# A change to a kernel

A Trainium2 kernel in raw Bass. Each change is traced through the code before it is run; then its result is given, and at the end why.

## The inputs

From the reference program:

~~~python
D_MODEL = 1024
BATCH = 1
SEQ = 256
DEPTH = 1
GRID_W = 64
CTX_LEN = 256
N_BRANCH = 3
D_BR = D_MODEL // 2
HY_ORDER = 2
HY_BANDS = 16
HY_POS_DIM = 1 + 2 * HY_BANDS
HY_FILTER_HID = 64
HY_DECAY_SLOW = 3.07
HY_DECAY_FAST = 15.35
FN_GROUPS = 4
FN_GROUP_W = D_BR // FN_GROUPS
ML_HEADS = 4
ML_HD = D_BR // ML_HEADS
ML_CHUNK = 128
ML_FGATE_LO = 3.0
ML_FGATE_HI = 6.0
P_HY = 3 * D_BR
P_FN = D_BR
P_ML = 4 * D_BR
P_MLG = 4 * ML_HEADS
P_GATE = N_BRANCH * D_MODEL
OFF_FN = P_HY
OFF_ML = OFF_FN + P_FN
OFF_MLG = OFF_ML + P_ML
OFF_GATE = OFF_MLG + P_MLG
P_TOT = OFF_GATE + P_GATE
MOE_GROUPS = 4
MOE_PER_GROUP = 4
MOE_EXPERTS = MOE_GROUPS * MOE_PER_GROUP
MOE_TOPK = 2
EXPERT_HID = D_MODEL // 4
EPS = 1e-6
DEPTH_2 = 2
HEAD_DIM = 64
D_MIX = D_MODEL
A_HEADS = (3 * D_MIX) // (8 * HEAD_DIM)
A_WIDTH = A_HEADS * HEAD_DIM
IDX_HEADS = 4
IDX_DIM = HEAD_DIM
DSA_TOPK_MAX = 256
B_HEADS = D_MIX // (4 * HEAD_DIM)
B_QK_DIM = HEAD_DIM // 2
B_WIDTH = B_HEADS * HEAD_DIM
def setup_inputs(seed=0):
    out = dict(first_inputs(seed))
    for name, value in second_inputs(seed + 1).items():
        if name != "x":
            out[name + "_2"] = value
    return out
def setup_inputs(seed=0):
    import zlib
    import numpy as np
    out = dict(_drawn_inputs(seed))
    spreads = {}
    factors = {'norm1_w': 3.059,
     'norm2_w': 5.322,
     'hy_f_freq': 3.845,
     'ml_conv_b': 8.0,
     'ml_norm_w': 5.69,
     'moe_rg_b': 8.0,
     'moe_re_b': 8.0,
     'diff_lambda_2': 3.7,
     'diff_subln_2': 8.0,
     'g_attn_2': 6.464,
     'g_ffn_2': 5.451,
     'g_final_2': 5.578}
    for name, (base, spread) in spreads.items():
        noise = np.random.default_rng([zlib.crc32(name.encode()), seed]).standard_normal(out[name].shape)
        drawn = base * np.exp(spread * noise) if base else spread * noise
        out[name] = __import__('jax').numpy.asarray(drawn.astype(out[name].dtype))
    for name, factor in factors.items():
        out[name] = (out[name] * factor).astype(out[name].dtype)
    return out
~~~

## The kernel

This version passes the check below. Parts that the changes do not touch are left out, as marked.

~~~python
import math
from contextlib import ExitStack
import concourse.bass as bass
import numpy as np
from concourse import mybir
F32 = mybir.dt.float32
I32 = mybir.dt.int32
ALU = mybir.AluOpType
ACT = mybir.ActivationFunctionType
AX = mybir.AxisListType
P = 128
T = 256
NT = T // P
D = 1024
KD = D // P
DBR = D // 2
# ... lines 17 to 27 left out
A_H, B_H, C_H, HD = 6, 4, 6, 64
# ... lines 29 to 37 left out
NS = 3
SLOT = 6144
CONST = {}
# ... lines 41 to 47 left out
NCONST = NTABLE
NEARLY, NFILTER = CONST["cs"][0], CONST["ict"][0]
COLS = [("c", "c", 0, 8), ("c_ctx", "c_ctx", 0, 8), ("c_2", "c_2", 0, 8), ("n1", "norm1_w", 0, 8), ("n2", "norm2_w", 0, 8),
        ("ga0", "g_attn_2", 0, 8), ("ga1", "g_attn_2", 8, 8), ("gf0", "g_ffn_2", 0, 8), ("gf1", "g_ffn_2", 8, 8),
        ("hcb", "hy_conv_b", 0, 12), ("mcb", "ml_conv_b", 0, 8), ("skip", "hy_skip", 0, 8),
        ("ab0", "ada_b", 0, 48), ("ab1", "b_ada_2", 0, 48), ("ab2", "b_ada_2", 48, 48),
        ("bz", "b_in", 0, 24), ("bg", "b_in", GATE0, 24),
        ("hcw", "hy_conv_w", 0, 108), ("mcw", "ml_conv_w", 0, 72)]
# ... lines 56 to 64 left out
def packed_columns(inputs):
    out = np.zeros((P, NCOL), np.float32)
    for name, src, at, n in COLS:
        flat = np.asarray(inputs[src], np.float32).reshape(-1)
        start = at if at >= GATE0 else at * P
        out[:, COL[name]:COL[name] + n] = flat[start:start + n * P].reshape(n, P).T
    gates = np.asarray(inputs["b_in"], np.float32)[0, MLG0:GATE0].reshape(2, 2, NH)
# ... lines 72 to 75 left out
def packed_filter(inputs):
    out = np.zeros((64, NFILT), np.float32)
    out[0:33, 0:64] = np.asarray(inputs["hy_f_w1"])[0]
    out[:, 64:128] = np.asarray(inputs["hy_f_w2"])[0]
    for i, name in enumerate(("hy_f_b1", "hy_f_b2", "hy_f_freq")):
        out[:, 128 + i] = np.asarray(inputs[name])[0]
    t = np.arange(T, dtype=np.float32) / np.float32(T)
    bands = np.linspace(1e-4, 15, 16, dtype=np.float32)
    ang = np.float32(2 * math.pi) * t[:, None] * bands[None, :]
    out[0:33, 131:131 + T] = np.concatenate([t[:, None], np.cos(ang), np.sin(ang)], -1).T
    return out
def packed_gate_columns(inputs):
    out = np.zeros((P, KD, 32), np.float32)
    w = np.asarray(inputs["w_in"], np.float32)[0, :, MLG0:GATE0]
    out[:, :, 0:16] = w.reshape(KD, P, 16).transpose(1, 0, 2)
    return out.reshape(P, KD * 32)
def packed_experts(inputs):
    def blocks(name):
        return np.asarray(inputs[name], np.float32)[0]
    def gate_up(gate, up, lo, hi):
        both = np.stack([gate[..., lo:hi], up[..., lo:hi]], -2)
        return np.ascontiguousarray(both.reshape(both.shape[0], KD, P, 2 * (hi - lo)))
    def down(w):
        return np.ascontiguousarray(w.reshape(w.shape[0], -1, 2, P, D).swapaxes(2, 3)).reshape(w.shape[0], -1, P, 2 * D)
    def grouped(w):
        return w.reshape(G1, 4, D, E1H).swapaxes(1, 2).reshape(G1, D, 4 * E1H)
    g2, u2 = blocks("w_exp_gate_2"), blocks("w_exp_up_2")
    return {"gate_up_1": gate_up(grouped(blocks("moe_w_gate")), grouped(blocks("moe_w_up")), 0, 4 * E1H),
            "down_1": down(blocks("moe_w_down").reshape(G1, 4 * E1H, D)),
# ... lines 105 to 110 stand in the diff
        o, w = CONST[name]
        blob[: a.shape[0], o:o + w] = a.reshape(a.shape[0], w)
    def rows(a):
        return a.reshape(NT, P, -1).transpose(1, 0, 2)
    put("ident", np.eye(P))
    put("ones", np.ones((P, P)))
    put("strips", (np.arange(P)[:, None] % 32 == np.arange(20)).astype(np.float32))
    t = np.arange(T, dtype=np.float32) / np.float32(T)
# ... lines 119 to 132 left out
    sel = np.zeros((P, 2, NH))
# ... lines 134 to 136 left out
    gsel = np.zeros((P, 2, 64))
# ... lines 138 to 142 left out
    put("tneg", -t.reshape(NT, P).T)
    inv = [1.0 / (500000.0 ** (np.arange(0, r, 2, dtype=np.float32) / r)) for r in (16, 8)]
    put("eps", np.full((P, 1), EPS))
    put("quarter", (np.arange(P)[:, None] // 32 == np.arange(4)).astype(np.float32))
    put("inv", np.tile(np.concatenate(inv).astype(np.float32), (P, 1)))
    return blob
G1 = E1 // 4
NA = 12
PASSES = ("q", "k", "kc", "v", "vc", "o", "vh", "x1", "x2", "fn")
IN1_UNIT = {"q": 0, "k": 1, "kc": 1, "v": 2, "vc": 2, "o": 3, "vh": 4, "x1": 5, "x2": 6, "fn": 7}
ROWS = ("v", "vc", "o")
ADA_UNITS = [("ada0", u) for u in range(NA)] + [("ada1", u) for u in range(NA)]
# ... lines 155 to 157 left out
NROW = 2 * NA - 4
SUMMED_AT = 128
C_AT = {"c_ctx": 0, "c": 6, "c_2": 26}
MERGE_ORDER = (2, 1, 0)
QUAD = 4608
def unit_order():
    loads, releases = ADA_UNITS[0:4], ADA_UNITS[0:4]
    for p, name in enumerate(PASSES):
        a, b = ADA_UNITS[4 + 2 * p:6 + 2 * p]
        unit = ("in1", IN1_UNIT[name])
        loads = loads + ([unit] if unit not in loads else []) + [a, b]
        held = [unit] if name not in ("k", "v") else []
        early = 5 + 2 * p not in SUMMED and 5 + 2 * p < LAST_STRIP
        releases = releases + [a] + ([b] + held if early else held + [b])
# ... lines 172 to 177 stand in the diff
ADA_GROUP = {3: 0, 7: 1, NCH - 1: 2}
def half_done(sem, p, half):
    name = PASSES[p]
# ... lines 181 to 183 left out
NCELL, CELL = 9, NS * SLOT // 9
CAP, NB = 96, 3
MOE_WIDTHS = {"moe1": (4 * E1H,), "moe2": (1024, 1024, 768)}
MOE_JOBS = {"moe1": G1, "moe2": E2}
def moe_steps(name):
    return [(j, c, w) for j in range(MOE_JOBS[name]) for c, w in enumerate(MOE_WIDTHS[name])]
def unit_plan():
    plan, n, wide = {}, 0, 0
    used, full, cfull = [0] * NCELL, [0] * NS, [0] * NCELL
    order = {unit: i + 1 for i, unit in enumerate(RELEASES)}
    at, quads = [0] * (NS * SLOT // 512), [0] * 4
    for name, j in LOADS:
        if name in ("merge", "out1"):
            s = wide % NS
            wide, full[s] = wide + 1, full[s] + 1
            span, count = range(12 * s, 12 * s + 12), full[s]
        else:
            s = min(range(4), key=lambda i: at[9 * i])
            quads[s] += 1
            span, count = range(9 * s, 9 * s + 9), quads[s]
        plan.setdefault(name, {})[j] = (s, max(at[i] for i in span), count)
        for i in span:
            at[i] = order[name, j]
    plan = {name: (tuple(units[j] for j in sorted(units)),) for name, units in plan.items()}
    n = len(RELEASES)
    used = [max(at[4 * c:4 * c + 4]) for c in range(NCELL)]
# ... lines 210 to 216 left out
    for name, count, body in STAGES:
        if body:
            steps = moe_steps(name)
            first, at, gu, dn = 3 * (wide % NS), 0, [], []
            for s in range(len(steps) + 1):
                if name == "moe2" and s and (s - 1) % 3 == 0:
                    first, at = (first + KD) % NCELL if s == 1 else first, 0
                if s < len(steps):
                    gu.append([narrow((first + at + k) % NCELL) for k in range(KD)])
                    at += KD
# ... lines 227 to 257 left out
IN1_COLS = (ML0, ML0 + DBR, ML0 + 2 * DBR, ML0 + 3 * DBR, 0, DBR, 2 * DBR, 3 * DBR)
# ... lines 259 to 261 left out
R_EXP, R_SQ, R_H3, R_DEC, R_FT, R_LAM = 6144, 6144, 10240, 3072, 14336, 15104
# ... lines 263 to 266 left out
R_MG, R_MA, R_MT, R_YA, R_HE, R_SE, R_ST, R_YE, R_IOTA, R_MW, R_YB, R_ROW = 0, 2048, 4096, 6144, 8192, 9728, 9920, 10944, 11968, 12096, 12288, 14400
# ... lines 268 to 271 left out
TURN_BANK = {"index": 4, "B": 4, "A0": 2, "A1": 7, "A2": 2, "C0": 2, "C1": 2, "C2": 2}
# ... lines 273 to 285 left out
def build(nc, A, blob_in, out):
    with ExitStack() as ctx:
        def sb(name, shape, dt=F32):
            return ctx.enter_context(nc.sbuf_tensor(name, shape, dt))
        sems = {}
        def sem(name):
            if name not in sems:
                sems[name] = ctx.enter_context(nc.semaphore(name))
            return sems[name]
        ring = sb("ring", [P, NS, SLOT])
        blob = sb("blob", [P, NCONST])
# ... lines 297 to 300 left out
        late = sb("late", [P, 2 * D])
# ... lines 302 to 337 left out
        ps = ctx.enter_context(nc.psum_tensor("ps", [P, 8, 512], F32))
        def const(name, n=P):
            o, w = CONST[name]
            return blob[0:n, o:o + w]
        def const2(name):
            return const(name).rearrange("p (b n) -> p b n", b=NT)
        def region(off, *shape):
            n = int(np.prod(shape))
            v = arena[:, off:off + n]
            if len(shape) == 1:
                return v
            names = "abcd"[:len(shape)]
            return v.rearrange(f"p ({' '.join(names)}) -> p {' '.join(names)}", **dict(zip(names, shape)))
# ... lines 351 to 361 left out
        gi, gf, gm, gB = (late[0:64, 512 * i:512 * (i + 1)] for i in range(4))
# ... lines 363 to 369 left out
        macc = late[:, :].rearrange("p (k n) -> p k n", k=KD)
        sgm = rowv[:, :].rearrange("p (i m n) -> p i m n", i=2, m=2)
        h3 = region(R_H3, NT, 2, 2, DBR)
        srow = region(R_SQ, 2 * DBR)
        xn2 = xn[:, :].rearrange("p (b n) -> p b n", b=NT)
        hTc = late[:, :].rearrange("p (k n) -> p k n", k=KD)
        all_ps = ps[:, :, :].rearrange("p b n -> p (b n)")
        full = [sem(f"slot{s}_full") for s in range(NS)]
        quad_full = [sem(f"quad{s}_full") for s in range(4)]
        quads = ring[:, :, :].rearrange("p s n -> p (s n)").rearrange("p (s n) -> p s n", s=4)
        cell_full = [sem(f"cell{c}_full") for c in range(NCELL)]
        cells = ring[:, :, :].rearrange("p s n -> p (s n)").rearrange("p (c n) -> p c n", c=NCELL)
# ... lines 382 to 388 left out
        one_head = [rowv[:, :].rearrange("p (h n) -> p h n", h=4), late[:, 0:D].rearrange("p (h n) -> p h n", h=4)]
# ... lines 390 to 399 left out
        fetch = [blob[0:CAP, CONST[name][0]:CONST[name][0] + D] for name in ("cs", "ict")]
        block = ctx.enter_context(nc.Block())
        @block.sync
        def _(sp):
            def enter(entry):
                s, free, _ = entry
# ... lines 406 to 415 stand in the diff
                                 w.rearrange("(k p) n -> p k n", p=P)).then_inc(full[s], 16)
                sp.dma_start(ring[:, s, 4096:SLOT].rearrange("p (k n) -> p k n", k=2),
                             wd.rearrange("(k p) n -> p k n", p=P)).then_inc(full[s], 16)
            def straight(name, j):
                if (name, j) in SUMS_BEFORE:
# ... lines 421 to 434 stand in the diff
                    o, w = IN2_COLS[j]
                    columns(s, A["w_in_2"][int(name[-1]), :, o:o + w], w)
                elif name.startswith("out2"):
                    columns(s, A["w_out_2"][int(name[-1]), :, h], 512)
                elif name == "ff":
                    chunk(s, A["w_ff_gate_2"][0, :, c], A["w_ff_up_2"][0, :, c], A["w_ff_down_2"][0, c, :])
                else:
                    gate_and_branch(s, j)
            def gate_and_branch(s, j):
                k, half = MERGE_ORDER[j // 2], j % 2
                src = A["w_in"][0, :, GATE0 + (2 * k + half) * 512:GATE0 + (2 * k + half + 1) * 512]
                dst = ring[:, s, 0:4096].rearrange("p (k n) -> p k n", k=KD)
                for a in (0, 4):
                    sp.dma_start(dst[:, a:a + 4, :],
                                 src[a * P:(a + 4) * P, :].rearrange("(k p) n -> p k n", p=P)).then_inc(full[s], 16)
                sp.dma_start(ring[:, s, 4096:SLOT].rearrange("p (k n) -> p k n", k=NBR),
                             A["w_branch"][0, k, :, half * 512:(half + 1) * 512].rearrange("(k p) n -> p k n", p=P)
                             ).then_inc(full[s], 16)
            for name, j in LOADS:
                straight(name, j)
            done = {}
            def gate_up_cell(name, step, k):
                job, c, width = moe_steps(name)[step]
                cell, free, _, _ = PLAN[name][0][step][k]
                sp.wait_ge(used, free)
                src = {"moe1": "gate_up_1", "moe2": ("gate_up_2", "gate_up_2", "gate_up_last")[c]}[name]
                src = A[src][job, c, k] if src == "gate_up_2" else A[src][job, k]
                sp.dma_start(cells[:, cell, 0:2 * width], src).then_inc(cell_full[cell], 16)
            def down_cell(name, step, m):
                job, c, width = moe_steps(name)[step]
                cell, free, _, _ = PLAN[name][1][step][m]
                sp.wait_ge(used, free)
                src = A["down_1"][job, m] if name == "moe1" else A["down_2"][job, 4 * c + m]
                sp.dma_start(cells[:, cell, :], src).then_inc(cell_full[cell], 16)
# ... lines 469 to 483 left out
            for b in range(NT):
                sp.wait_ge(sem("y_final"), b + 1)
                sp.dma_start(out[0, b * P:(b + 1) * P, :], xn2[:, b, :]).then_inc(sem("stored"), 16)
            sp.wait_ge(sem("stored"), 16 * NT)
        @block.gpsimd
        def _(pool):
            pool.dma_start(region(R_DEC, 2048), A["hy_decay"][0].rearrange("o d c -> (o d c)").partition_broadcast(P)
                           ).then_inc(sem("decay_in"), 16)
            pool.wait_ge(sem("half_mm"), 2)
            pool.dma_start(blob[:, NFILTER:NCONST], blob_in[:, NFILTER:NCONST]).then_inc(sem("rows_in"), 16)
            pool.dma_start(wmlg[:, :, :].rearrange("p k n -> p (k n)"), A["gate_columns"][:, :]).then_inc(sem("rows_in"), 16)
            pool.dma_start(rowv[:, :], A["b_in"][0, ML0 + 2 * DBR:MLG0].partition_broadcast(P)).then_inc(sem("rows_in"), 16)
            pool.dma_start(mlnw[:, :], A["ml_norm_w"][0].partition_broadcast(P)).then_inc(sem("rows_in"), 16)
            pool.dma_start(rb1[:, 0:4], A["moe_rg_b"][0].partition_broadcast(P)).then_inc(sem("rows_in"), 16)
            pool.dma_start(rb1[:, 4:20], A["moe_re_b"][0].partition_broadcast(P)).then_inc(sem("rows_in"), 16)
            pool.dma_start(rw[:, :, 0:4], A["moe_rg_w"][0].rearrange("(k p) n -> p k n", p=P)).then_inc(sem("rows_in"), 16)
            pool.dma_start(rw[:, :, 4:20], A["moe_re_w"][0].rearrange("(k p) n -> p k n", p=P)).then_inc(sem("rows_in"), 16)
            pool.dma_start(subln[:, :, :].rearrange("p a b -> p (a b)"),
                           A["diff_subln_2"].rearrange("a b -> (a b)").partition_broadcast(P)).then_inc(sem("rows_in"), 16)
            pool.dma_start(posi[:, :], A["positions_2"][0].rearrange("(b p) -> p b", p=P), allow_slow_non_contiguous=True).then_inc(sem("rows_in"), 16)
            pool.wait_ge(sem("hy_u"), 3)
            pool.dma_start(lamr[:, :, :, :].rearrange("p a b c -> p (a b c)"),
                           A["diff_lambda_2"].rearrange("a b c -> (a b c)").partition_broadcast(P)).then_inc(sem("rows_in"), 16)
            for name in ("moe1", "moe2"):
                for r0 in range(0, MOE_JOBS[name] * CAP, T):
                    r1 = min(r0 + T, MOE_JOBS[name] * CAP)
                    pool.dma_start(sorted_of[name][r0:r1, :], A["x"][0, 0:r1 - r0, :]).then_inc(sem(f"{name}_sorted"), 16)
            pool.wait_ge(sem("turned"), 6)
            pool.dma_start(late[:, 0:D], A["norm_f_w"].partition_broadcast(P)).then_inc(sem("late_in"), 16)
            pool.dma_start(late[:, D:2 * D], A["g_final_2"].partition_broadcast(P)).then_inc(sem("late_in"), 16)
            pool.wait_ge(sem("router_mm"), 1)
            pool.dma_start(rw[:, :, 0:E2], A["w_router_2"][0].rearrange("(k p) n -> p k n", p=P)).then_inc(sem("rows_in"), 16)
            for i, name in enumerate(("moe1", "moe2")):
                pool.wait_ge(sem("flag"), i + 1)
                over = pool.value_load(flags[P - 1:P, i:i + 1], min_val=0, max_val=1)
                with pool.If(over > 0):
                    pool.drain()
                with pool.Else():
# ... lines 522 to 535 left out
                    for t_ in range(picked[name]):
                        for b in range(NT):
                            dst = region((R_YA, R_YB)[t_], NT, D)[:, b, :]
# ... lines 539 to 541 left out
                pool.drain()
        @block.tensor
        def _(pe):
            mm = nc.tensor.matmul
            def busy(n, bank, at=0):
                for _ in range(n):
                    mm(ps[:, bank, at:at + T], const("ones"), blob[:, 0:T], start=True, stop=True)
# ... lines 549 to 552 left out
            def unit(entry):
                s, _, n = entry
                pe.wait_ge(full[s], DMA3 * n)
# ... lines 556 to 571 left out
            def gate_rows(a):
                pe.wait_ge(sem("diag"), a + 1)
                for g in range(16):
                    last = mm(ps[:, 4 + g // 4, (g % 4) * P:(g % 4 + 1) * P], const("ones"), xn[:, g * P:(g + 1) * P],
                              start=True, stop=True)
                last.then_inc(sem("gaterow_mm"), 1)
            def strip_rows(i):
# ... lines 579 to 584 left out
                pe.wait_ge(quad_full[s], DMA3 * n)
                at, rows = (0, 32) if i < 4 else (C_AT["c" if name == "ada0" else "c_2"] - (i - 4), NROW)
                for r in range(2):
                    for g in range(4):
                        k = 2 * g + r
                        last = mm(ps[32 * g:32 * g + rows, 2, :], cstrip[:, k, at:at + rows], quads[:, s, k * 512:(k + 1) * 512],
                                  start=r == 0 and i <= 4, stop=r == 1 and (i < 4 or i == LAST_STRIP))
                last.then_inc(sem("strip_mm") if i < 4 or i == LAST_STRIP else used, 1)
            def strip_columns(i):
                name, u = ADA_UNITS[i]
                s = PLAN[name][0][u][0]
                if i in SUMMED:
                    pe.wait_ge(sem("ada_sum"), SUMMED.index(i) + 1)
                    pe.wait_ge(sem("mod_in"), 1)
                    w, o, n = const("ones")[:, 0:1], SUMMED_AT + 4 * (i - 4), 1
                elif i < 4:
                    pe.wait_ge(sem("strip_in"), i + 1)
                    w, o, n = const("strips")[:, 0:C_AT["c"] + 1:C_AT["c"]], 8 * i, 2
                elif i == LAST_STRIP:
                    pe.wait_ge(sem("strip_in"), 5)
                    w, o, n = const("strips")[:, 0:NROW], 32, NROW
                else:
                    return
                for m in range(4):
                    if i == LAST_STRIP:
                        dst = ps[:, 3, o + m:o + m + 4 * NROW - 3:4]
                    else:
                        dst = ps[:, 3, o + n * m:o + n * m + n]
                    last = mm_strips(dst, quads[:, s, 4096 + m * P:4096 + (m + 1) * P], w, start=True, stop=True)
                last.then_inc(used, 1)
# ... lines 615 to 620 left out
            mm(ps[0:64, 0, 0:T], fw1, feats, start=True, stop=True).then_inc(sem("filter_mm"), 1)
            pe.wait_ge(sem("ident_in"), 16)
            pe.wait_ge(sem("c_act"), 1)
            strip_rows(0)
# ... lines 625 to 633 stand in the diff
            filter_rows(0, 1, 4)
            strip_rows(2)
            filter_rows(1, 0, 6)
            strip_columns(2)
# ... lines 638 to 645 stand in the diff
                    busy(fill[b], spare)
                    pe.wait_ge(sem("normed"), NT * i + b + 1)
                    for k in range(KD):
                        last = nc.tensor.transpose(ps[:, bank + k // 2, (k % 2) * T + b * P:(k % 2) * T + (b + 1) * P],
# ... lines 650 to 652 left out
            def hT_part(name, k):
                if k % 2 == 0:
                    pe.wait_ge(sem("hT_low" if k < KD // 2 else "hT_high"), 2 * TRS.index(name) + 1 + (k % 4) // 2)
            def rows_by(s, src, bank, n=512, name=None):
                for b in range(NT):
                    for k in range(KD):
                        if b == 0 and name:
                            hT_part(name, k)
# ... lines 661 to 668 stand in the diff
                for half in range(2):
                    if name in ROWS:
                        n_dve += 1
# ... lines 672 to 675 left out
            def bank_free(p, half):
# ... lines 677 to 679 left out
                else:
                    pe.wait_ge(sem("filter_h3"), 4)
            def source(p):
# ... lines 683 to 688 left out
            def piece(p, i):
                s, _, n = entries[IN1_UNIT[PASSES[p]]]
                if i == 0:
                    pe.wait_ge(quad_full[s], DMA3 * n)
                src, half = source(p), i // 2
                if i % 2 == 0:
                    bank_free(p, half)
                if PASSES[p] in ROWS:
                    for k in range(4 * (i % 2), 4 * (i % 2) + 4):
# ... lines 698 to 704 stand in the diff
                    last.then_inc(sem("half_mm"), 1)
                elif i == 3:
                    done_sem(p, last)
            def norm_of_filters():
                pe.wait_ge(sem("hT_low"), 4)
                pe.wait_ge(sem("hT_high"), 4)
                pe.wait_ge(sem("filter_sq"), 1)
                for o in range(2):
                    for g, (b, ri) in enumerate((b, ri) for b in range(NT) for ri in range(2)):
                        last = mm(ps[32 * g:32 * g + 32, 6 + o, :], const("ones")[:, 0:32], sq(b, o, ri), start=True, stop=True)
                last.then_inc(sem("filter_rows_mm"), 1)
            def norm_columns_of_filters():
                pe.wait_ge(sem("filter_rows_in"), 1)
                for c in range(2 * NBR):
                    last = mm_strips(ps[:, 6, c:c + 1], srow[:, c * P:(c + 1) * P], const("strips")[:, 0:1], start=True, stop=True)
                last.then_inc(sem("filter_ssum"), 1)
            def spectrum(i):
# ... lines 722 to 724 left out
                else:
                    pe.wait_ge(sem("kn_in"), 1)
                    pe.wait_ge(sem("spectra_tables_in"), 16)
# ... lines 728 to 732 left out
            def gate_rows_in():
                pe.wait_ge(sem("rows_in"), 16 * N_ROWS_IN)
                for i, src in enumerate((hTc, hT)):
# ... lines 736 to 741 left out
            def gates_apart():
                pe.wait_ge(sem("ml_ready"), 2)
                pe.wait_ge(sem("rows_in"), 16 * N_ROWS_IN)
                for i in range(2):
                    last = mm(ps[0:64, 4 + i, :], const("gsel")[:, 64 * i:64 * i + 64], gate_in, start=True, stop=True)
                last.then_inc(sem("gates_mm"), 1)
            def gate_columns():
# ... lines 749 to 791 left out
            def in_pass(p, between):
# ... lines 793 to 797 left out
                if a == 10:
                    busy(3, 5)
                strip_columns(a)
# ... lines 801 to 805 left out
                strip_columns(a + 1)
                between(3)
            def with_filters(i):
                if i == 1:
                    norm_of_filters()
                elif i == 3:
                    norm_columns_of_filters()
            def with_spectra(first):
                def between(i):
                    if i % 2:
                        spectrum(first + i // 2)
                return between
            def with_gates(i):
                if i == 0:
                    busy(3, 3, T)
                    gates_apart()
                elif i == 3:
                    gate_columns()
                    row_maxima(0)
                    ml_scores(0)
            def with_head(h):
# ... lines 827 to 830 left out
                    else:
                        ml_values(2 * h + i // 2)
                        if i == 3 and h < 3:
                            ml_scores(h + 1)
# ... lines 835 to 842 stand in the diff
            in_pass(2, with_spectra(0))
            in_pass(3, with_spectra(2))
            in_pass(4, nothing)
            gate_rows_in()
# ... lines 847 to 850 left out
            def gates_of(n):
                if n % 2 == 0:
                    unit(merge_entries[n // 2])
                if n >= 2:
                    pe.wait_ge(sem("mg_sig"), n - 1)
                elif n == 0:
# ... lines 857 to 866 left out
            def branch_of(n):
# ... lines 868 to 872 left out
                for i in range(2):
                    m = 2 * (n % 2) + i
                    for c in range(NBR):
                        o = 4096 + c * 512 + m * P
                        last = mm(ps[:, 2 * (n % 2) + 1, i * T:(i + 1) * T], ring[:, s, o:o + P], z[:, y0 + c, :],
# ... lines 878 to 882 left out
            def fnet_columns():
                pe.wait_ge(sem("z_in"), n_act)
                pe.wait_ge(sem("ml_h"), 8)
                for b in range(NT):
                    for g in range(4):
                        last = mm(ps[:, 4 + 2 * b + g // 2, (g % 2) * T:(g % 2 + 1) * T], z[:, ZFN + g, b * P:(b + 1) * P], const("ccsc"),
# ... lines 889 to 997 left out
            def moe_mm(name, i):
# ... lines 999 to 1033 left out
                def gather(j, x0):
# ... lines 1035 to 1037 left out
                    for k in range(KD):
                        dst = ps[:, x0 + k // 4, (k % 4) * CAP:(k % 4 + 1) * CAP]
# ... lines 1040 to 1059 left out
                def small():
                    gather(0, 3)
                    gathered = 1
                    for s in range(len(steps) + 1):
# ... lines 1064 to 1069 left out
                        job, c, width = steps[s] if s < len(steps) else (jobs, 0, 0)
# ... lines 1071 to 1141 left out
                pe.drain()
            def router(name, i):
                for r in range(2):
                    pe.wait_ge(sem("hT_high" if r else "hT_low"), 2 * TRS.index(name) + 2)
# ... lines 1146 to 1160 left out
            for l in range(2):
# ... lines 1162 to 1183 left out
                whole, first, second = range(KD), range(KD // 2), range(KD // 2, KD)
# ... lines 1185 to 1342 left out
                busy(4, 7)
# ... lines 1344 to 1348 left out
                def rows_turned(k):
                    if k in (0, 2, 3, 7):
                        pe.wait_ge(sem("yT"), 4 * l + {0: 1, 2: 2, 3: 3, 7: 4}[k])
                    elif k == 5:
# ... lines 1353 to 1355 left out
                if l == 0:
                    for c, entry in enumerate(PLAN["ff"][0]):
                        s = unit(entry)
                        chunk_mm(s, 2 * c + 2, c == 0, c == NCH - 1, group=ADA_GROUP.get(c))
            pe.wait_ge(sem("rows_in"), 16 * (N_ROWS_IN + 2))
            busy(2, 0)
            router("f1", 1)
            busy(6, 0)
            moe_mm("moe2", 1)
        @block.scalar
        def _(act):
            ac = nc.scalar.activation
            def sqrt_of(i, width, src, dst):
                act.wait_ge(sem("ms"), i)
                ac(dst, src, ACT.Sqrt).then_inc(sem("std"), 1)
            def row_std(src, b, at, scale=1.0):
                ac(region(R_MA, D), src[:, b, :], ACT.Square, scale=scale, accum_out=st[:, at + b:at + b + 1])
                act.drain()
                ac(st[:, at + 2 + b:at + 3 + b], st[:, at + b:at + b + 1], ACT.Sqrt, scale=1.0 / D, bias=const("eps")
                   ).then_inc(sem("row_std"), 1)
            def block_stds(c, again=False):
                ac(warm[:, :], const("ones")[:, 0:1], ACT.Sqrt)
# ... lines 1378 to 1381 left out
                        act.wait_ge(sem("row_scaled"), b + 1)
                        row_std(xn2, b, 8, st[:, 4 + b:5 + b])
            act.dma_start(colv[:, :], A["columns"][:, :]).then_inc(sem("cols_in"), 16)
            act.dma_start(blob[:, 0:NEARLY], blob_in[:, 0:NEARLY]).then_inc(sem("ident_in"), 16)
# ... lines 1386 to 1394 stand in the diff
                    last = ac(dst[:, k, :], ps[:, bank + k // 2, (k % 2) * T:(k % 2 + 1) * T], ACT.Identity,
                              bias=shift[:, k:k + 1], scale=gain[:, k:k + 1])
                    if k % 2:
                        last.then_inc(sem("hT_high"), 1)
            def strip_in(i):
# ... lines 1400 to 1402 left out
                ac(quads[:, s, 4096:4608], ps[:, 2, :], ACT.Copy).then_inc(sem("strip_in"), 1)
            std = st[:, 2:4]
            act.wait_ge(sem("cols_in"), 16)
            act.wait_ge(sem("cstrip_zero"), 1)
# ... lines 1407 to 1412 stand in the diff
            sqrt_of(1, 2, st[:, 0:2], std)
# ... lines 1414 to 1427 stand in the diff
                       "x1": (z[:, 4:8], 4), "x2": (z[:, 8:12], 8), "fn": (z[:, ZFN:ZFN + 4], 12)}
            def z_in(name, half):
                p = PASSES.index(name)
                act.wait_ge(*half_done(sem, p, half))
                dst, b0 = targets[name]
                for m in (2 * half, 2 * half + 1):
                    last = ac(dst[:, m, :], ps[:, half, (m % 2) * T:(m % 2 + 1) * T], ACT.Identity, bias=col("bz", b0 + m))
# ... lines 1435 to 1439 left out
            def ml_exp(j):
                act.wait_ge(sem("ml_w"), j + 1)
                w = xn[:, (j % 2) * 1024:(j % 2 + 1) * 1024]
                ac(w, w, ACT.Exp).then_inc(sem("ml_exp"), 1)
# ... lines 1444 to 1467 left out
            ac(gm, gf, ACT.Abs)
            act.drain()
            ac(gm, gm, ACT.Exp, scale=-1.0)
            act.drain()
            ac(gm, gm, ACT.Ln, bias=1.0).then_inc(sem("function_done"), 1)
            act.wait_ge(sem("ml_cols_mm"), 1)
            ac(en[:, :].rearrange("p (b d h) -> p b d h", b=NT, d=2),
               ps[:, 4, 0:128].rearrange("p (b d x) -> p b d x", b=NT, d=2)[:, :, :, 0:NH], ACT.Exp, scale=-1.0).then_inc(sem("ml_cols"), 1)
            ml_exp(0)
            for h, name in enumerate(("vh", "x1", "x2", "fn")):
# ... lines 1478 to 1514 left out
            ac(lamt[:, 0:4], lamt[:, 0:4], ACT.Exp).then_inc(sem("function_done"), 1)
# ... lines 1516 to 1523 left out
            def moe_silu(name, i):
# ... lines 1525 to 1536 left out
                def small():
                    he_in(0, 3)
                    for s in range(len(steps) + 1):
                        a0, x0 = 3 * (s % 2), 3 * ((s + 1) % 2)
                        if s < len(steps):
                            job, c, width = steps[s]
# ... lines 1543 to 1545 left out
                            for t_ in range(NB):
                                if s:
                                    act.wait_ge(sem(f"{name}_act"), NB * (s - 1) + t_ + 1)
                                ac(sg[:, t_, 0:width // 4], ps[:, a0 + t_, 0:width // 4], ACT.Silu).then_inc(sem(f"{name}_silu"), 1)
# ... lines 1550 to 1590 left out
                act.drain()
# ... lines 1592 to 1601 left out
            ac(rt[:, :, 31:32], rt[:, :, 30:31], ACT.Exp).then_inc(sem("rt_exp"), 1)
            moe_silu("moe1", 0)
            block_stds(1, again=True)
            for l in range(2):
# ... lines 1606 to 1615 left out
                def heads_in(name):
                    i0, i1 = TURNS[name]
                    act.wait_ge(sem("fm_mm"), turned_count(l, name))
                    at = TURN_BANK[name] * 512
                    ac(region(R_FM, NFM * T)[:, i0 * T:i1 * T], all_ps[:, at:at + (i1 - i0) * T], ACT.Copy).then_inc(sem("fm_in"), 1)
# ... lines 1621 to 1628 left out
                def probs_in(j):
# ... lines 1630 to 1632 left out
                    dst, src_ = pt[:, 0:heads * 2 * P], all_ps[:, 3072:3072 + heads * 2 * P]
                    if qb == 0:
                        dst, src_ = (t.rearrange("p (h s n) -> p h s n", s=2, n=P)[:, :, 0, :] for t in (dst, src_))
                    ac(dst, src_, ACT.Copy).then_inc(sem("pt_in"), 1)
# ... lines 1637 to 1706 left out
            ac(rt[:, :, 31:32], rt[:, :, 30:31], ACT.Exp).then_inc(sem("rt_exp"), 1)
# ... lines 1708 to 1710 left out
        def _(dve):
            v = nc.vector
            fence = dve.drain
# ... lines 1714 to 1727 left out
            def ada_sum(name, u):
                s, _, n = PLAN[name][0][u]
                of, ready = (ring, full) if name == "ada2" else (quads, quad_full)
                dve.wait_ge(ready[s], DMA3 * n)
# ... lines 1732 to 1759 left out
            def norm_columns(n, dst, gain, shift, bank=4):
                dve.wait_ge(sem("turned"), 2 * n - 1)
                for k in range(KD // 2):
                    last = v.tensor_scalar(dst[:, k, :], ps[:, bank + k // 2, (k % 2) * T:(k % 2 + 1) * T],
                                           gain[:, k:k + 1], shift[:, k:k + 1], ALU.mult, ALU.add)
                    if k % 2:
                        last.then_inc(sem("hT_low"), 1)
# ... lines 1767 to 1789 left out
                v.tensor_scalar(xn2[:, b, :], x[:, b, :], st[:, 4 + b:5 + b], None, ALU.mult).then_inc(sem("normed"), 1)
            for i, (b, o) in enumerate((b, o) for b in range(NT) for o in range(2)):
                bank = (0, 4, 6, 0)[i]
                dve.wait_ge(sem("filter_mm"), 3 + i)
# ... lines 1794 to 1802 stand in the diff
                fence()
                v.scalar_tensor_tensor(ga[:, 0:8], mod[:, 8:16], 1.0, col(gain, 0, 8), ALU.add, ALU.mult)
                fence()
            def ada_rest(a, gain):
# ... lines 1807 to 1811 left out
            def conv(blocks, j0, w, wcount, bias, acc):
# ... lines 1813 to 1816 left out
                for a, b in enumerate(blocks):
                    v.tensor_copy(acc[:, a], bc(col(bias, b).unsqueeze(2), P, GR, GW))
                fence()
                for dr in (-1, 0, 1):
                    for dc in (-1, 0, 1):
# ... lines 1822 to 1825 left out
                        for a, b in enumerate(blocks):
# ... lines 1827 to 1829 left out
                for a, b in enumerate(blocks):
# ... lines 1831 to 1838 left out
            def v_in(name, b):
                p = PASSES.index(name)
# ... lines 1841 to 1844 left out
            def o_in(b):
                dve.wait_ge(*half_done(sem, PASSES.index("o"), b))
                v.tensor_tensor(og[:, b, :], ps[:, b, :], rowv[:, DBR:2 * DBR], ALU.add).then_inc(sem("vo_in"), 1)
            dve.wait_ge(used, USED["ada0"][3])
            both = ps[:, 3, 0:32].rearrange("p (n i) -> p i n", i=2)
            v.tensor_copy(modc[:, :], both[:, 0, :])
            v.tensor_copy(modn[:, 0:16], both[:, 1, :]).then_inc(sem("mod_in"), 1)
            ada_first(0, "n1")
            v.tensor_tensor(modc[:, :], modc[:, :], col("ab0", 0, 16), ALU.add)
            fence()
# ... lines 1855 to 1860 stand in the diff
                    last = v.tensor_tensor(pq(b, o, 1), h3[:, b, o, 1, :], h3[:, b, o, 0, :], ALU.subtract)
            last.then_inc(sem("filter_pq"), 1)
            dve.wait_ge(sem("ctx_in"), 16)
            norm_rows(2, late[:, :].rearrange("p (b d) -> p b d", b=NT))
# ... lines 1865 to 1985 left out
            dve.wait_ge(used, USED["ada1"][NA - 1])
# ... lines 1987 to 2198 left out
            def moe_act(name, i, between):
# ... lines 2200 to 2238 left out
                def index():
                    if name == "moe1":
                        hot = [msk[:, :, 0:jobs]]
                    else:
                        hot = [rt[:, :, 48:48 + jobs], rt[:, :, 56:56 + jobs]]
                    v.tensor_scalar(w_all[:, 0, 0:jobs], iota[:, 0:jobs], float(CAP), -float(CAP) - 1.0, ALU.mult, ALU.add)
                    fence()
                    v.tensor_tensor(pos[:, :, 0:jobs], slots[:, :, 0:jobs],
                                    bc(w_all[:, 0, 0:jobs].unsqueeze(1), P, NT, jobs), ALU.add)
                    fence()
                    for t_, h in enumerate(hot):
                        for b in range(NT):
                            v.tensor_tensor_reduce(w_all[:, 1, 0:jobs], h[:, b, 0:jobs], pos[:, b, 0:jobs], 1.0, 0.0,
                                                   ALU.mult, ALU.add, rowx[:, 2 * t_ + b:2 * t_ + b + 1])
                            fence()
                    v.tensor_copy(rowj[:, 0:NT * len(hot)], rowx[:, 0:NT * len(hot)])
                    fence()
                    for t_, h in enumerate(hot):
                        for b in range(NT):
                            v.tensor_tensor_reduce(w_all[:, 1, 0:jobs - 1], h[:, b, 0:jobs - 1], pos[:, b, 0:jobs - 1], 1.0, 0.0,
                                                   ALU.mult, ALU.add, rowx[:, 2 * t_ + b:2 * t_ + b + 1])
                            v.tensor_scalar(roww[:, 2 * t_ + b:2 * t_ + b + 1], h[:, b, jobs - 1:jobs], -1.0, 1.0, ALU.mult, ALU.add)
                            fence()
                            if name == "moe2":
                                v.tensor_tensor(roww[:, 2 * t_ + b:2 * t_ + b + 1], roww[:, 2 * t_ + b:2 * t_ + b + 1],
                                                rt[:, b, 35 + t_:36 + t_], ALU.mult)
                    n = NT * len(hot)
                    v.tensor_copy(rowi[:, 0:n], rowx[:, 0:n]).then_inc(sem(f"{name}_index"), 1)
                    fence()
                def small():
                    he_in(0, 3)
                    index()
                    for s in range(len(steps) + 1):
                        a0, x0 = 3 * (s % 2), 3 * ((s + 1) % 2)
                        if s < len(steps):
                            job, c, width = steps[s]
# ... lines 2275 to 2301 left out
                    for b in range(NT):
                        dve.wait_ge(sem(f"{name}_spread"), 2 * b + 2)
                        rest = all_ps[:, b * D:(b + 1) * D]
# ... lines 2305 to 2401 left out
            for l in range(2):
# ... lines 2403 to 2405 left out
                def rotate(units, off, heads, w, half, f):
                    dve.wait_ge(sem("pj_in"), 12 * l + 2 * units)
                    rows = pj[:, :, off:off + heads * w].rearrange("p b (h n) -> p b h n", n=w)
                    x1, x2 = rows[:, :, :, 0:half], rows[:, :, :, half:2 * half]
# ... lines 2410 to 2464 left out
                def mask_scores(j):
# ... lines 2466 to 2471 left out
                    scale = float(32 if br == "B" else HD) ** -0.5
# ... lines 2473 to 2497 left out
                def outputs_in(j):
# ... lines 2499 to 2505 left out
                    dst = xn2[:, qb, c:c + heads * HD].rearrange("p (h n) -> p h n", n=HD)
# ... lines 2507 to 2604 left out
                    dve.wait_ge(used, USED["ff"][NCH - 1])
                    add_gated(1, 0, D, all_ps[:, 2048 + D:4096], 1).then_inc(sem("block_in"), 1)
                    for b in range(NT):
                        block_rows(9 + b, b)
# ... lines 2609 to 2615 stand in the diff
        "g_final_2"]
def kernel(**inputs):
    import concourse.bacc as bacc
    from concourse.bass_utils import run_bass_kernel_spmd
    nc = bacc.Bacc("TRN2", target_bir_lowering=False, num_devices=1)
    arrays, aps = {}, {}
    for name in _INS:
        a = np.ascontiguousarray(inputs[name])
# ... lines 2624 to 2630 stand in the diff
    tables = nc.dram_tensor("in_tables", (P, NTABLE), F32, kind="ExternalInput").ap()
    out = nc.dram_tensor("out_y", (1, T, D), F32, kind="ExternalOutput").ap()
    build(nc, aps, tables, out)
    got = run_bass_kernel_spmd(nc, [arrays], core_ids=[0])
    return got.results[0]["out_y"]
~~~

## The check

Each version is built for the chip and then run in the instruction-level simulator with its race detector on. The run must end, and the outputs must be finite and agree with the reference within bounds. A version can fail by a data race, a semaphore race, a deadlock, NaN or inf, wrong values, a read of memory that it has not written, or a refusal by the build. The simulator fills memory that was never written with NaN and refuses most reads of bytes that still belong to an earlier tile.

## Change 1, to the kernel above

~~~diff
--- before.py
+++ after.py
@@ -105,6 +105,14 @@
             "gate_up_2": np.stack([gate_up(g2, u2, 0, 1024), gate_up(g2, u2, 1024, 2048)], 1),
             "gate_up_last": gate_up(g2, u2, 2048, FF),
             "down_2": down(blocks("w_exp_down_2"))}
+def packed_units(inputs):
+    first, rest, w = (np.asarray(inputs[n], np.float32)[0] for n in ("ada_w", "w_ada_2", "w_in"))
+    source = {"ada0": (first, lambda j: 512 * j), "ada1": (rest, lambda j: 512 * j), "in1": (w, lambda j: IN1_COLS[j])}
+    out = np.zeros((len(QUAD_UNITS), P, KD, 512), np.float32)
+    for i, (name, j) in enumerate(QUAD_UNITS):
+        a, at = source[name]
+        out[i] = a[:, at(j):at(j) + 512].reshape(KD, P, 512).swapaxes(0, 1)
+    return out.reshape(len(QUAD_UNITS), P, KD * 512)
 def shape_constants():
     blob = np.zeros((P, NTABLE), np.float32)
     def put(name, a):
@@ -172,6 +180,7 @@
     rest = [("merge", j) for j in range(6)] + [("out1", j) for j in range(2)]
     return loads + rest, releases + rest
 LOADS, RELEASES = unit_order()
+QUAD_UNITS = [unit for unit in LOADS if unit[0] in ("ada0", "ada1", "in1")]
 STAGES = ([("moe1", 12 * G1, 1), ("in2_0", 6, 0), ("ada2", 1, 0), ("out2_0", 2, 0)]
           + NCH * [("ada2", 1, 0), ("ff", 1, 0)] + [("in2_1", 6, 0), ("out2_1", 2, 0), ("moe2", 35 * E2, 1)])
 SUMS_BEFORE = {}
@@ -406,10 +415,13 @@
                 if free:
                     sp.wait_ge(used, free)
                 return s
-            def columns(s, src, width, of=ring, ready=full):
-                dst = of[:, s, 0:KD * width].rearrange("p (k n) -> p k n", k=KD)
+            def columns(s, src, width):
+                dst = ring[:, s, 0:KD * width].rearrange("p (k n) -> p k n", k=KD)
                 for a, b in ((0, 3), (3, 6), (6, 8)):
-                    sp.dma_start(dst[:, a:b, :], src[a * P:b * P, :].rearrange("(k p) n -> p k n", p=P)).then_inc(ready[s], 16)
+                    sp.dma_start(dst[:, a:b, :], src[a * P:b * P, :].rearrange("(k p) n -> p k n", p=P)).then_inc(full[s], 16)
+            def quad(s, src):
+                for a, b in ((0, 3), (3, 6), (6, 8)):
+                    sp.dma_start(quads[:, s, a * 512:b * 512], src[:, a * 512:b * 512]).then_inc(quad_full[s], 16)
             def chunk(s, wg, wu, wd):
                 for i, w in enumerate((wg, wu)):
                     sp.dma_start(ring[:, s, i * 2048:(i + 1) * 2048].rearrange("p (k n) -> p k n", k=KD),
@@ -421,14 +433,10 @@
                     sp.wait_ge(sem("ada_sum"), len(SUMMED) + SUMS_BEFORE[name, j])
                 s = enter(PLAN[name][0][j])
                 h, c = slice(j * 512, (j + 1) * 512), slice(j * CH, (j + 1) * CH)
-                if name == "ada0":
-                    columns(s, A["ada_w"][0, :, h], 512, quads, quad_full)
-                elif name == "ada1":
-                    columns(s, A["w_ada_2"][0, :, h], 512, quads, quad_full)
+                if (name, j) in QUAD_UNITS:
+                    quad(s, A["quad_units"][QUAD_UNITS.index((name, j))])
                 elif name == "ada2":
                     columns(s, A["w_ada_2"][1, :, h], 512)
-                elif name == "in1":
-                    columns(s, A["w_in"][0, :, IN1_COLS[j]:IN1_COLS[j] + 512], 512, quads, quad_full)
                 elif name == "out1":
                     columns(s, A["w_out"][0, :, h], 512)
                 elif name.startswith("in2"):
@@ -625,9 +633,9 @@
             pe.wait_ge(sem("filter_h"), 1)
             mm(ps[0:64, 1, 0:T], fw2, fb, start=True, stop=True).then_inc(sem("filter_mm"), 1)
             strip_columns(0)
-            busy(7, 7)
             strip_rows(1)
             strip_columns(1)
+            busy(4, 7)
             pe.wait_ge(sem("filter_h"), 2)
             pe.wait_ge(sem("w3_in"), 16)
             filter_rows(0, 0, 0)
@@ -638,8 +646,6 @@
             pe.wait_ge(sem("filter_h3"), 1)
             filter_rows(1, 1, 0)
             strip_rows(3)
-            strip_columns(3)
-            pe.wait_ge(sem("filter_h3"), 3)
             def turn(name, bank=4, fill=(0, 0), spare=0):
                 i = TRS.index(name)
                 for b in range(NT):
@@ -661,8 +667,10 @@
                         last = mm(ps[:, bank + b, 0:n], src[:, k, b * P:(b + 1) * P], w512(s, k, 0, n, n),
                                   start=k == 0, stop=k == KD - 1)
                 return last
+            pe.wait_ge(sem("filter_h3"), 3)
             turn("x1")
-            busy(3, 2)
+            strip_columns(3)
+            busy(4, 7)
             entries = PLAN["in1"][0]
             taken, mms, n_act, n_dve, n_half = [], [], 0, 0, 0
             for name in PASSES:
@@ -698,7 +706,9 @@
                         last = mm(ps[:, half, :], src[:, k, half * P:(half + 1) * P], quads[:, s, k * 512:(k + 1) * 512],
                                   start=k == 0, stop=k == KD - 1)
                 else:
-                    for k in range(KD):
+                    for k in ((0, 1, 4, 5, 2, 3, 6, 7) if p == i == 0 else range(KD)):
+                        if p == i == 0:
+                            hT_part("x1", k)
                         last = mm(ps[:, half, (i % 2) * T:(i % 2 + 1) * T], quads[:, s, k * 512 + i * P:k * 512 + (i + 1) * P],
                                   src[:, k, :], start=k == 0, stop=k == KD - 1)
                 if i == 1:
@@ -835,8 +845,6 @@
                 return between
             def nothing(i):
                 return None
-            pe.wait_ge(sem("hT_low"), 2)
-            pe.wait_ge(sem("hT_high"), 2)
             in_pass(0, nothing)
             turn("ctx")
             in_pass(1, with_filters)
@@ -1386,9 +1394,6 @@
             act.dma_start(h_flat[0:64, 0:NFILT], A["filter"][:, :]).then_inc(sem("filter_in"), 16)
             act.dma_start(x[:, :, :], A["x"][0].rearrange("(b p) d -> p b d", p=P)).then_inc(sem("x_in"), 16)
             act.dma_start(fw3, A["hy_f_w3"][0]).then_inc(sem("w3_in"), 16)
-            act.dma_start(late[:, :].rearrange("p (b d) -> p b d", b=NT),
-                          A["ctx"][0].rearrange("(b p) d -> p b d", p=P)).then_inc(sem("ctx_in"), 16)
-            act.dma_start(blob[:, NEARLY:NFILTER], blob_in[:, NEARLY:NFILTER]).then_inc(sem("spectra_tables_in"), 16)
             def turned(n, dst, gain, shift, bank=4):
                 act.wait_ge(sem("turned"), 2 * n)
                 for k in range(KD // 2, KD):
@@ -1407,6 +1412,12 @@
             for i, name in enumerate(("c", "c_ctx", "c_2")):
                 ac(cstrip[:, :, C_AT[name]], col("c", 8 * i, 8), ACT.Silu)
             ac(cact[:, :], col("c", 0, 24), ACT.Silu).then_inc(sem("c_act"), 1)
+            act.wait_ge(sem("decay_in"), 16)
+            act.wait_ge(sem("ident_in"), 16)
+            ac(region(R_DEC, 2048), region(R_DEC, 2048), ACT.Abs)
+            act.drain()
+            for b in range(NT):
+                ac(region(R_EXP + 2048 * b, 2048), region(R_DEC, 2048), ACT.Exp, scale=const("tneg")[:, b:b + 1]).then_inc(sem("decay"), 1)
             act.wait_ge(sem("filter_a"), 1)
             ac(fb, fa, ACT.Sin).then_inc(sem("filter_h"), 1)
             strip_in(0)
@@ -1414,14 +1425,11 @@
             act.wait_ge(sem("filter_a"), 2)
             ac(fc, fa, ACT.Sin).then_inc(sem("filter_h"), 1)
             strip_in(1)
-            act.wait_ge(sem("decay_in"), 16)
-            act.wait_ge(sem("ident_in"), 16)
-            ac(region(R_DEC, 2048), region(R_DEC, 2048), ACT.Abs)
-            act.drain()
-            for b in range(NT):
-                ac(region(R_EXP + 2048 * b, 2048), region(R_DEC, 2048), ACT.Exp, scale=const("tneg")[:, b:b + 1]).then_inc(sem("decay"), 1)
             strip_in(2)
+            act.dma_start(late[:, :].rearrange("p (b d) -> p b d", b=NT),
+                          A["ctx"][0].rearrange("(b p) d -> p b d", p=P)).then_inc(sem("ctx_in"), 16)
             strip_in(3)
+            act.dma_start(blob[:, NEARLY:NFILTER], blob_in[:, NEARLY:NFILTER]).then_inc(sem("spectra_tables_in"), 16)
             act.wait_ge(sem("gains"), 1)
             turned(1, hT, ga, mod)
             targets = {"q": (z[:, ZQ:ZQ + 4], 16), "k": (z[:, ZK:ZK + 4], 20), "kc": (kc, 20), "vh": (z[:, 0:4], 0),
@@ -1794,9 +1802,6 @@
                 dve.wait_ge(sem("decay"), b + 1)
                 v.tensor_tensor(h3[:, b, o, :, :].rearrange("p d n -> p (d n)"), ps[:, bank:bank + 2, :].rearrange("p a n -> p (a n)"),
                                 region(R_EXP + 2048 * b + 1024 * o, 1024), ALU.mult).then_inc(sem("filter_h3"), 1)
-            fence()
-            v.memset(h3[0:1, 0, :, 1, :], 0.0)
-            fence()
             def ada_first(a, gain):
                 fence()
                 v.tensor_tensor(mod[:, 0:16], modn[:, 0:16], col(f"ab{a}", 0, 16), ALU.add)
@@ -1855,6 +1860,8 @@
             v.scalar_tensor_tensor(gac[:, :], modc[:, 8:16], 1.0, col("n1", 0, 8), ALU.add, ALU.mult).then_inc(sem("gains"), 1)
             fence()
             norm_columns(1, hT, ga, mod)
+            v.memset(h3[0:1, 0, :, 1, :], 0.0)
+            fence()
             for o in range(2):
                 for b in range(NT):
                     v.tensor_tensor(pq(b, o, 0), h3[:, b, o, 0, :], h3[:, b, o, 1, :], ALU.add)
@@ -2609,7 +2616,7 @@
             router2()
             moe_act("moe2", 1, last_scaled)
             last_rows(1)
-_INS = ["x", "c", "ctx", "c_ctx", "ada_w", "ada_b", "norm1_w", "norm2_w", "w_in", "b_in", "hy_conv_w", "hy_conv_b", "hy_f_w1",
+_INS = ["x", "c", "ctx", "c_ctx", "ada_b", "norm1_w", "norm2_w", "w_in", "b_in", "hy_conv_w", "hy_conv_b", "hy_f_w1",
         "hy_f_b1", "hy_f_w2", "hy_f_b2", "hy_f_w3", "hy_f_freq", "hy_decay", "hy_skip", "ml_conv_w", "ml_conv_b",
         "ml_norm_w", "w_branch", "w_out", "moe_rg_w", "moe_rg_b", "moe_re_w", "moe_re_b", "norm_f_w", "c_2", "positions_2", "w_in_2", "w_out_2", "diff_lambda_2", "diff_subln_2",
         "w_ada_2", "b_ada_2", "g_attn_2", "g_ffn_2", "w_ff_gate_2", "w_ff_up_2", "w_ff_down_2", "w_router_2",
@@ -2624,7 +2631,7 @@
         arrays[f"in_{name}"] = a
         aps[name] = nc.dram_tensor(f"in_{name}", a.shape, mybir.dt.from_np(a.dtype), kind="ExternalInput").ap()
     for name, a in (("columns", packed_columns(inputs)), ("filter", packed_filter(inputs)),
-                    ("gate_columns", packed_gate_columns(inputs)), *packed_experts(inputs).items()):
+                    ("gate_columns", packed_gate_columns(inputs)), ("quad_units", packed_units(inputs)), *packed_experts(inputs).items()):
         arrays[f"in_{name}"] = a
         aps[name] = nc.dram_tensor(f"in_{name}", a.shape, F32, kind="ExternalInput").ap()
     arrays["in_tables"] = shape_constants()
~~~

### Trace

1. Hunks in order.
   - `packed_units`: host array, one `[P, KD*512]` block per quad unit.
   - `QUAD_UNITS`: the ada0, ada1 and in1 entries of `LOADS`.
   - `columns` loses `of`/`ready`; new `quad` fills `quads[:, s, 0:4096]` and increments `quad_full[s]`.
   - `straight` routes quad units to `A["quad_units"]`.
   - PE: `busy(7, 7)` goes; `busy(4, 7)` now stands before `filter_h` 2.
   - PE: `strip_columns(3)` and the `filter_h3` 3 wait move.
   - PE: after `turn("x1")`, `busy(3, 2)` gives way to `strip_columns(3)` and `busy(4, 7)`.
   - PE: the first piece takes k order 0,1,4,5,2,3,6,7 with `hT_part`; the two hT waits before `in_pass(0)` go.
   - ACT: the ctx and table DMAs move later, the decay block earlier.
   - DVE: the `h3` memset moves after `norm_columns(1)`.
   - `_INS` drops `ada_w`; `quad_units` is added.

2. Packing. Is the layout the one the matmuls read? `a[:, at:at+512].reshape(KD, P, 512).swapaxes(0, 1)` gives [p, k, n] = a[k*128+p, at+n]. The former load's `"(k p) n -> p k n"` gives the same at k*512+n. For ada units the offset is 512*j, as `h` was; for in1 it is `IN1_COLS[j]`, with `w_in` still an input. `IN1_COLS` stands later in the module but is read only when the function is called. Closed: same bytes in the same columns.

3. Semaphore count of `quad`. Three DMAs cover columns 0:1536, 1536:3072 and 3072:4096, each adding 16 to `quad_full[s]`, exactly as the three old ones did. `enter` still waits on `used` before them. The ranges stop at 4096, below the 4096:4608 strip area that ACT writes. The three remaining printed `columns` calls that are affected (ada2, out1, out2) take the default ring and `full`. Printed uses of `A["ada_w"]` are gone with the routing. Closed.

4. First `busy(4, 7)`, before `filter_rows(0, 0, 0)`. It writes `ps[:, 7, 0:256]` from `const("ones")` and `blob[:, 0:T]`, whose load was waited for by `ident_in`. Bank 7 is next written by `filter_rows(1, 0, 6)` later on the same queue. The Trainium skill's TensorE page says matmuls start and complete in program order. The removed `busy(7, 7)` used the same bank nearby. Closed.

5. Could `strip_columns(3)` after `turn` deadlock? `turn("x1")` waits for `normed`, produced by DVE, whose printed increment precedes the filter loop and `dve.wait_ge(used, USED["ada0"][3])`. The wait `filter_h3` 3 needs only the first three products, which need filter matmuls 0 to 2 and `decay` 1 and 2; ACT now gives decay before `filter_a`, on `decay_in` and `ident_in`, both independent DMAs. `strip_columns(3)` waits for `strip_in` 4, which ACT gives before its `gains` wait. No cycle appears.

6. Banks across `turn("x1")`. The filter products use banks 0-1, 4-5, 6-7, 0-1 in turn (`bank = (0, 4, 6, 0)[i]`). With `filter_h3` at 3, banks 4 to 7 have been read, so the transposes may overwrite them. The wait now stands directly before `turn`. Closed.

7. What do the transposes leave behind? `turn(name, bank=4, ...)` writes `ps[:, bank + k // 2, (k % 2) * T + b * P : ...]` for all k in 0..7:
   - k=0: bank 4, columns 0:128 (b=0) and 128:256 (b=1).
   - k=3: bank 5, columns 256:512.
   - k=6: bank 7, columns 0:256.
   - k=7: bank 7, columns 256:512.

   The readers are DVE `norm_columns(1, hT, ga, mod)`, banks 4 and 5, after `turned` 1, and ACT `turned(1, hT, ga, mod)` for k in 4..7, banks 6 and 7, after `act.wait_ge(sem("turned"), 2 * n)`, that is 2.

8. Does the second `busy(4, 7)` touch these? Its body is `mm(ps[:, bank, at:at + T], const("ones"), blob[:, 0:T], start=True, stop=True)` with at=0 and T=256. It writes bank 7, columns 0:256: exactly the transposed x of k=6. The former filler here, `busy(3, 2)`, wrote bank 2, outside 4 to 7.

9. Is there an order that puts ACT's read first? On PE, between `turn` and the filler there is only `strip_columns(3)`, with its waits on `strip_in` 4. ACT gives that in `strip_in(3)`, before `act.wait_ge(sem("gains"), 1)` and before `turned(1, ...)`. So no wait of PE covers ACT's read of bank 7. Conversely, does any wait of ACT cover the filler? `busy` carries no increment; `turned` 2 comes from `turn`, ahead of the filler.

   `gains` comes from DVE after `used` reaches `USED["ada0"][3]`, which `strip_columns(3)` supplies as the fourth release, also ahead of the filler. So ACT cannot start its read before `strip_columns(3)` completes, and then DVE does the modulation sums while the four matmuls run. The filler write and ACT's read of k=6, and of k=7 in the same bank, are unordered on both sides.

10. Consequence. On a typical schedule the filler lands first, and `hT[:, 6, :]` receives column sums of the blob instead of x, scaled and shifted. Whatever the timing, PE writes and ACT reads bank 7 with nothing between them; the Trainium skill's PSUM page also calls for ordering between two engines on one bank × quadrant. A race detector sees this before any output comparison.

11. First piece order. With p = i = 0, `hT_part` gives `hT_low` 1 at k=0, `hT_high` 1 at k=4, `hT_low` 2 at k=2 and `hT_high` 2 at k=6 (x1 has index 0, since its `turned` number is 1). `start` is on k=0, first, and `stop` on k=7, last. Later pieces follow on the same queue with all four counts met. Closed.

12. The memset of `h3[0:1, 0, :, 1, :]`. It now follows the fences of `ada_first` and later ones, so the products are complete, and its own `fence()` precedes the `pq` sums. Both are DVE. Closed.

13. ACT moves. The decay block reads `R_DEC` and const `tneg` after both waits, and writes columns 6144:10240, away from 3072:5120. Whether the early filter buffers lie there stands in left-out lines. The ctx and table DMAs are only issued later, and their users wait on `ctx_in` and `spectra_tables_in`. No fault is visible here.

14. Weighing. Packing, counts, hT order and memset close. The second `busy(4, 7)` overwrites live bank 7 with no order against ACT's read, and this holds on every schedule. Wrong values would follow from it, but the unordered pair of accesses is met first. The forecast is a data race in PSUM bank 7.

Verdict before the run: it fails with a data race (chance of passing: 4 in 100).

### Result

The version failed with a data race.

~~~text
PsumBankConflict: PSUM bank conflict (core 0): Activation READ(ps) and the earlier PE WRITE(ps) both use PSUM bank 7, partitions 0-31, and nothing orders them: the earlier instruction is PE instruction #130 and engine Activation is only synchronized with PE instructions through #126.
Prior Instruction I-1317 :  PE Matmult out=[dt.float32@ps_set+3584:[[4096, 128], [1, 256]]] in=[dt.float32@blob_set:[[5303, 128], [1, 256]], dt.float32@blob_set+128:[[5303, 128], [1, 128]]] start_tensor_calc=True stop_tensor_calc=True tile_size=(128, 128) tile_position=(0, 0) 
Current Instruction I-15819 : ACT Activation out=[dt.float32@hT_set+1536:[[2048, 128], [1, 256]]] in=[dt.float32@ps_set+3584:[[4096, 128], [1, 256]], dt.float32@mod_set+6:[[48, 128], [1, 1]], dt.float32@ga_set+6:[[16, 128], [1, 1]], 0] func=ActivationFunctionType.Identity 
~~~

## Trying a fix

Steps 8 and 9 found it: `ps+3584` is bank 7, column 0 (7*512); ACT's `hT+1536` and `ga+6` are k=6. PE #130 is likely the last of four fillers, beyond #126, through which ACT is ordered. The filler needs a free bank.

~~~diff
--- before.py
+++ after.py
@@ -671,5 +671,5 @@
             turn("x1")
             strip_columns(3)
-            busy(4, 7)
+            busy(4, 2)
             entries = PLAN["in1"][0]
             taken, mms, n_act, n_dve, n_half = [], [], 0, 0, 0
~~~

Bank 2 holds only the strip rows there. `strip_columns(3)` has waited for `strip_in` 4, so ACT has read them, and the next `strip_rows` follows on PE and starts afresh. Banks 4 to 7 keep the transposes. No semaphore count changes. The remaining risk is a second fault hidden behind the first, in the moved memset, DMAs or decay block, or in the reordered first piece; the visible orders support all of these. Chance of passing: 88 in 100.

The patched version passed the check.

The pass confirms that the filler's bank was the fault and that nothing else in change 1 trips this check; the patched version was not run on a chip. The patch cures the fault: the write leaves bank 7, and no wait is added. It gives up only the filler's move to bank 7. The call of the next `strip_rows`, on which the try rests for bank 2, stands in left-out lines. Setting the filler back before `strip_columns(3)` would not have mended bank 7. No hunk of the change was tested alone.

## Why change 1 failed

Two engines that touch one PSUM bank × quadrant need an order between them, whatever the values; the rule is in the Trainium skill's PSUM page. Before the change the filler here was `busy(3, 2)`, outside the transposes' banks 4 to 7, and `strip_columns(3)` before it had already waited for ACT's read of bank 2.

On a chip the filler would overwrite k=6 if it landed before ACT's read, and the same page says a simultaneous TensorE write and ScalarE read there raise `PSUM_COLLISION`. Neither was run on a chip.

The trace in hindsight. The forecast was right. Steps 7 to 9 decided it: live bank 7, no increment on the filler, ACT's waits met by `strip_columns(3)`.

One statement in step 14 goes beyond the finding of step 9: that the filler "overwrites live bank 7" and "this holds on every schedule" does not follow. What holds on every schedule is the missing order; if ACT read first, nothing live would be overwritten. Step 10's "the filler lands first" agrees with the message for this run, which calls the PE write the earlier access; other schedules were not run.

Step 3 miscounts: it names three remaining printed `columns` calls (ada2, out1, out2), but `columns(s, A["w_in_2"][int(name[-1]), :, o:o + w], w)` and the out2 call, `columns(s, A["w_out_2"][int(name[-1]), :, h], 512)`, make it four with ada2 and out1. All use `ring` and `full`, so the step's conclusion stands.

Step 13 names only columns 6144:10240 as written by the decay block, but its first activation, with `ACT.Abs`, also writes `R_DEC`, columns 3072:5120, in place. The step left the early filter buffers to left-out lines; the pass of the patched version, with the same moves, settles that for the check.

To carry over. When a filler matmul is moved or retargeted, list which PSUM banks still hold unread results at its new place, and, if it writes one of them, check that a semaphore orders each reader of that bank with it; where the filler writes the same columns as the unread results, that must be a wait of PE ahead of the filler to keep them, since an increment on the filler would only order the read after the overwrite.
